# Hybrid block: chunked recurrent mixer, depthwise convolution and gated feed-forward

A Trainium2 kernel in Tile, and a series of changes to it. Each change is traced through the code, then its result is given.

The kernel works on a [1024, 512] activation as 8 channel tiles, and its dense products use weights and inputs split into high and low `F32R` parts, summed in PSUM by `acc3`. For each tile `ct`, the generators `prep`, `values`, `chain` and `taps` build the chunk operands, solve a triangular system per chunk, carry the state over 8 chunks and apply the convolution. The `Weave` class interleaves these generators with dense matmul units while the code is traced; posted events such as `inner`, `solve` and `chain` decide what is traced before what. TensorE does matmuls and transposes, ScalarE the activations and most copies, VectorE the elementwise work and the solve. Tile adds the semaphores and gives out slots, so a single-buffered tag is safe only when the old tile's readers do not depend on work stuck behind the new tile's first write.

## The inputs

The reference program's inputs, by name, type and shape:

~~~text
x: float32 [1, 512, 1024]
pre_mix_norm: float32 [1, 1024]
post_mix_norm: float32 [1, 1024]
pre_ffn_norm: float32 [1, 1024]
post_ffn_norm: float32 [1, 1024]
w_in: float32 [1, 1024, 7168]
mu_rkv: float32 [1, 3, 1024]
mu_wag: float32 [1, 3, 1024]
decay_w0: float32 [1, 1024]
decay_w1: float32 [1, 1024, 64]
decay_w2: float32 [1, 64, 1024]
a_0: float32 [1, 1024]
a_1: float32 [1, 1024, 64]
a_2: float32 [1, 64, 1024]
g_1: float32 [1, 1024, 128]
g_2: float32 [1, 128, 1024]
vres_mu: float32 [0, 1024]
vres_0: float32 [0, 1024]
vres_1: float32 [0, 1024, 32]
vres_2: float32 [0, 32, 1024]
k_k: float32 [1, 1024]
k_a: float32 [1, 1024]
r_k: float32 [1, 16, 64]
gn_w: float32 [1, 1024]
gn_b: float32 [1, 1024]
w_rwkv_out: float32 [1, 1024, 1024]
conv_dw: float32 [1, 31, 1024]
conv_b: float32 [1, 1024]
conv_ln_w: float32 [1, 1024]
conv_ln_b: float32 [1, 1024]
w_conv_out: float32 [1, 1024, 1024]
w_out: float32 [1, 1024, 1024]
ffn_w_gate: float32 [1, 1024, 2816]
ffn_w_up: float32 [1, 1024, 2816]
ffn_w_down: float32 [1, 2816, 1024]
~~~

## The kernel

This version passes the check below. Parts that the changes do not touch are left out, as marked.

~~~python
import heapq
import math
from contextlib import ExitStack
import concourse.bass as bass
import concourse.tile as tile
from concourse import mybir
from concourse._compat import with_exitstack
F32 = mybir.dt.float32
F32R = mybir.dt.float32r
I32 = mybir.dt.int32
AF = mybir.ActivationFunctionType
ALU = mybir.AluOpType
AX = mybir.AxisListType
PSUM = bass.MemoryType.PSUM
P = 128
T = 512
TH = T // 2
D = 1024
NT = D // P
L = 64
NCH = T // L
HD = 64
B32 = 32
FF = 2816
NF = FF // P
KW = 31
WK = 4
WB = 4
NWO = 3
BUFS = (2, 2, 2, 2, 1, 1, 1)
LDT = 9.0
SOLVE = 22.0
TAP = 1.6
HOP = 1.35
WBF = 4
C0 = math.exp(-0.5)
RSQ = float(0x5F3759DF)
RMS_EPS = 1e-6
LN_EPS = 1e-5
GN_EPS = 64e-5
VECS = ["pre_mix_norm", "post_mix_norm", "pre_ffn_norm", "post_ffn_norm",
# ... lines 42 to 44 left out
NV = len(VECS)
WS = 16
C_ID, C_ONE, C_SEL, C_SELV = 0, 128, 128 + WS, 128 + 2 * WS
NC0 = 128 + 3 * WS
C_CEN, C_BO = NC0, NC0 + 128
C_STR, C_INC = NC0 + 256, NC0 + 320
C_EYE, C_RST = NC0 + 384, NC0 + 640
NC = NC0 + 640 + T
# ... lines 53 to 72 left out
def tile_hybrid_block(ctx, tc, xT, cst, prm, dwp, wl1, w2g, w_in, w_ro, w_co, w_o,
                      w_gt, w_up, w_dn, outT):
    nc = tc.nc
    V, G, S = nc.vector, nc.gpsimd, nc.scalar
    class Pinned:
        on, last, t, mode = False, None, 0.0, None
        def _pin(self, i, lhsT, rhs, tr=False):
            if self.on and self.last is not None:
                order(i, self.last)
# ... lines 82 to 88 left out
            if lhsT.dtype == F32R:
                self.t += max(0.112, 0.452e-3 * n)
            elif tr:
                self.t += 0.112
            elif m > 64:
# ... lines 94 to 97 left out
        def matmul(self, out, lhsT, rhs, **k):
            return self._pin(nc.tensor.matmul(out, lhsT=lhsT, rhs=rhs, **k), lhsT, rhs)
        def transpose(self, out, in_, idn):
            return self._pin(nc.tensor.transpose(out, in_, idn), in_, idn, True)
    PE = Pinned()
    def order(later, earlier):
        tc.add_manual_dep(later.ins, earlier.ins.name,
                          mybir.DependencyInfo(mybir.DependencyClass.NoSync,
                                               mybir.DependencyReason.DATA),
                          reason="psum accumulation order")
    cp = ctx.enter_context(tc.tile_pool(name="cp", bufs=1))
    wp = ctx.enter_context(tc.tile_pool(name="wp", bufs=WB))
    tp = ctx.enter_context(tc.tile_pool(name="tp", bufs=1))
    sp = ctx.enter_context(tc.tile_pool(name="sp", bufs=2))
    pd = ctx.enter_context(tc.tile_pool(name="pd", bufs=2, space=PSUM))
    pm = ctx.enter_context(tc.tile_pool(name="pm", bufs=2, space=PSUM))
    pc = ctx.enter_context(tc.tile_pool(name="pc", bufs=1, space=PSUM))
    py = ctx.enter_context(tc.tile_pool(name="py", bufs=1, space=PSUM))
    def tmp(name, tag=None, bufs=1, cols=T):
        return tp.tile([P, cols], F32, tag=tag or name, bufs=bufs, name=name)
    def f(ap):
        return ap.bitcast(F32)
    cs = cp.tile([P, NC], F32, name="cs")
    pr = cp.tile([P, NV * NT], F32, name="pr")
    dw = cp.tile([P, NT * KW], F32, name="dw")
    drv = cp.tile([P, 7 * NT], F32, name="drv")
# ... lines 124 to 132 left out
    reset = cs[:, C_RST:C_RST + T]
    def vec(name, ct, lo=0, hi=P):
        j = VECS.index(name) * NT + ct
        return pr[lo:hi, j:j + 1]
    def vecs(name, n=1):
        j = VECS.index(name) * NT
        return pr[:, j:j + n * NT]
    D_OMR, D_OMK, D_OMV, D_W0H, D_A0H, D_KAH, D_KAO = range(7)
    def der(d, ct):
        return drv[:, d * NT + ct:d * NT + ct + 1]
    E, O = slice(0, 64), slice(64, 128)
    def split(src, hi, lo):
        S.activation(out=hi, in_=src, func=AF.Copy)
        V.tensor_sub(lo, src, f(hi))
    def wload(wap, nk, eng=None):
        wf = wp.tile([P, nk * P], F32, tag="wf", bufs=WBF, name="wf")
        wh = wp.tile([P, nk * P], F32R, tag="wh", name="wh")
        wl = wp.tile([P, nk * P], F32R, tag="wl", name="wl")
        nc.sync.dma_start(out=wf, in_=wap)
        if eng is G:
            S.activation(out=wh, in_=wf, func=AF.Copy)
            S.activation(out=wl, in_=f(wh), func=AF.Copy, scale=-1.0)
            G.dma_start(out=wl, in_=wf, accum_op=ALU.add)
        else:
            split(wf, wh, wl)
        return wh, wl
    def acc3(ps, wh, wl, ks, rh, rl, first, last):
        n = len(ks)
        for j, k in enumerate(ks):
            a, b = wh[:, j * P:(j + 1) * P], wl[:, j * P:(j + 1) * P]
            PE.matmul(ps, lhsT=a, rhs=rh(k), start=first and j == 0, stop=False)
            PE.matmul(ps, lhsT=a, rhs=rl(k), start=False, stop=False)
            PE.matmul(ps, lhsT=b, rhs=rh(k), start=False, stop=last and j == n - 1)
    def dense(wap, rh, rl, eng=None, name="dn"):
        ps = pd.tile([P, T], F32, tag="dn", name=name)
        nk = wap.shape[1] // P
        for k0 in range(0, nk, WK):
            n = min(WK, nk - k0)
            wh, wl = wload(wap[:, k0 * P:(k0 + n) * P], n, eng)
            acc3(ps, wh, wl, range(k0, k0 + n), rh, rl, k0 == 0, k0 + n == nk)
        return ps
    def colstat(dst, src, rhs, blocks=4):
        for b in range(blocks):
            PE.matmul(dst(b), lhsT=src[:, b * P:(b + 1) * P], rhs=rhs, start=True, stop=True)
    def bcast(ps, lhs, blocks=4):
        for b in range(blocks):
            PE.transpose(ps[:, b * P:(b + 1) * P], lhs(b), ident)
    def spread(r8, rx):
        S.activation(out=rx.rearrange("p (a v) -> p a v", v=HD),
                     in_=r8.unsqueeze(2).to_broadcast([P, 8, HD]), func=AF.Copy)
    def rsqrt(v, n):
        y, t, w = (sp.tile([P, n], F32, tag=g_, bufs=2, name=g_) for g_ in ("ry", "rt", "rw"))
        V.tensor_scalar(out=y.bitcast(I32), in0=v.bitcast(I32), scalar1=-0.5, scalar2=RSQ,
                        op0=ALU.mult, op1=ALU.add)
        for _ in range(3):
            V.tensor_mul(t, v, y)
            V.scalar_tensor_tensor(out=w, in0=t, scalar=-0.5, in1=y, op0=ALU.mult, op1=ALU.mult)
            V.scalar_tensor_tensor(out=y, in0=w, scalar=1.5, in1=y, op0=ALU.add, op1=ALU.mult)
        return y
    def rstd_from(red, eps, n):
        a = sp.tile([P, n], F32, tag="st", bufs=6, name="ve")
        V.tensor_scalar_add(a, red, eps)
        b = sp.tile([P, n], F32, tag="st", bufs=6, name="sd")
        S.activation(out=b, in_=a, func=AF.Sqrt)
        r = sp.tile([P, n], F32, tag="st", bufs=6, name="rs")
        V.reciprocal(r, b)
        return r
    def red_rstd(ps_all, eps, blocks=4):
        red = sp.tile([P, blocks], F32, tag="st", bufs=6, name="red")
        V.tensor_reduce(out=red, in_=ps_all[:, :, :, 0], axis=AX.X, op=ALU.add)
        return rstd_from(red, eps, blocks)
    def all_rstd(ps_all, eps, blocks=4):
        r = red_rstd(ps_all, eps, blocks)
        bc = pm.tile([P, blocks * P], F32, tag="sm", name="bc")
        bcast(bc, lambda b: r[:, b:b + 1].to_broadcast([P, P]), blocks)
        return bc
    ctx_h = ExitStack()
    hp = ctx_h.enter_context(tc.tile_pool(name="hp", bufs=1))
    HH = hp.tile([P, NT, T + 2], F32R, tag="s1", name="HH")
    HL = hp.tile([P, NT, T + 2], F32R, tag="s2", name="HL")
# ... lines 213 to 216 left out
    LH = hp.tile([P, T], F32R, tag="LH", name="LH")
    LL = hp.tile([P, T], F32R, tag="LL", name="LL")
    GH = hp.tile([P, T], F32R, tag="GH", name="GH")
    GL = hp.tile([P, T], F32R, tag="GL", name="GL")
    xs = hp.tile([P, NT, T], F32, tag="ca", name="xs")
    wab = hp.tile([P, 4, NT, P], F32, tag="ya", name="wab")
    cpad = []
    for j in range(2):
        t_ = hp.tile([P, KW - 1 + T], F32, tag=f"cpad{j}", bufs=1, name=f"cpad{j}")
# ... lines 226 to 228 left out
    kq = ctx_q.enter_context(tc.tile_pool(name="kq", bufs=1))
    ctx_e = ExitStack()
    ep_ = ctx_e.enter_context(tc.tile_pool(name="early", bufs=1))
    XH = ep_.tile([P, NT, T], F32R, name="XH")
    XL = ep_.tile([P, NT, T], F32R, name="XL")
    first3 = [w_in[NT], w_in[0], w_in[2 * NT]]
    HK = WK * P
# ... lines 236 to 245 left out
    def sumsq(acc, src, first, name):
        if first:
            S.activation(out=acc, in_=src, func=AF.Square)
        else:
            sq = tmp(name, "sq", 2)
            S.activation(out=sq, in_=src, func=AF.Square)
            V.tensor_add(acc, acc, sq)
    ps3 = [p_.tile([P, T], F32, tag=g_, name="dn") for p_, g_ in ((pd, "dn"), (pd, "dn"), (py, "y"))]
# ... lines 254 to 265 left out
    psx = pm.tile([P, 4, 1, WS], F32, tag="sm", name="psx")
    colstat(lambda b: psx[:, b, 0, :], acc, ones)
    bcx = all_rstd(psx, RMS_EPS)
    bx = ep_.tile([P, T], F32, name="bx")
    S.activation(out=bx, in_=bcx, func=AF.Copy)
    def normed():
        for k in range(NT):
            V.scalar_tensor_tensor(out=xs[:, k, :], in0=xs[:, k, :],
                                   scalar=vec("pre_mix_norm", k), in1=bx,
                                   op0=ALU.mult, op1=ALU.mult)
            split(xs[:, k, :], hh(k), hl(k))
# ... lines 277 to 283 left out
    Pbd = []
    kp = None
    acts = {}
    def act(n_):
        if n_ not in acts:
            acts[n_] = hp.tile([P, NT, T], F32, tag=n_, name=n_)
        return acts[n_]
    def load_rest():
        nc.sync.dma_start(out=wab[:, 0], in_=wl1[:, 0:NT * P])
        nc.sync.dma_start(out=wab[:, 1], in_=wl1[:, NT * P:2 * NT * P])
        nc.sync.dma_start(out=cs[:, NC0:], in_=cst[:, NC0:])
        nc.sync.dma_start(out=dw, in_=dwp)
        V.tensor_scalar_mul(dw, dw, 0.5)
    low = {}
    def low_weights(g):
        if g:
            t_ = hp.tile([P, 4, NT, P], F32R, tag="ca", name="wg4")
        else:
            t_ = ep_.tile([P, 4, NT, P], F32R, name="wa4")
        wa = wab[:, g]
        wb = wab[:, 2 + g]
        for (lo, hi, nm) in (((0, 64, "mu_w"), (64, 128, "mu_a")), ((0, 128, "mu_g"),))[g]:
            mu = vecs(nm).unsqueeze(2).to_broadcast([P, NT, hi - lo])
            V.tensor_mul(wb[:, :, lo:hi], wa[:, :, lo:hi], mu)
        V.tensor_sub(wa, wa, wb)
        split(wa, t_[:, 0], t_[:, 1])
        split(wb, t_[:, 2], t_[:, 3])
        low[g] = t_
    def low_rank(g):
        t_ = low[g]
        lo_f = ep_.tile([P, T], F32, name="lo_f")
        pa, pb_ = (pm.tile([P, T], F32, tag=g_, bufs=1, name="lora") for g_ in ("sb", "fi"))
# ... lines 316 to 327 left out
    def low_rank1():
        t_ = low[1]
        d = {}
        def mm(k):
            if k == 0:
                d["ps"] = pd.tile([P, T], F32, tag="dn", name="lora")
            for q, rh, rl in ((0, hh, hl), (2, hhs, hls)):
                acc3(d["ps"], t_[:, q, k, :], t_[:, q + 1, k, :], [k], rh, rl,
                     k + q == 0, k == NT - 1 and q == 2)
            if k == NT - 1:
                lo_f = tmp("lo_f", "th")
                S.activation(out=lo_f, in_=d["ps"], func=AF.Tanh, scale=0.5)
                S.activation(out=lo_f, in_=lo_f, func=AF.Identity, scale=0.5, bias=0.5)
                split(lo_f, GH, GL)
                wv.post("low1")
        wv.items.append(((), lambda: [(lambda eng: None, [lambda k=k: mm(k) for k in range(NT)])]))
    def open_loop():
        nonlocal kp
        ctx_e.close()
        kp = ctx_w.enter_context(tc.tile_pool(name="kp", bufs=2))
        for j in range(2):
            t_ = kp.tile([P, NCH, P], F32, tag=f"Pbd{j}", bufs=1, name=f"Pbd{j}")
            G.memset(t_, 0.0)
            Pbd.append(t_)
    def ktmp(name, bufs=1, cols=T):
        pool = kp if name == "mu_v" else kq
        return pool.tile([P, cols], F32, tag=name, bufs=bufs, name=name)
    def lerp(ps, dmu, nm, ct):
        t_ = ktmp(nm, bufs=2 if nm == "mu_r" else 1)
        S.activation(out=t_, in_=ps, func=AF.Identity, scale=der(dmu, ct))
        V.scalar_tensor_tensor(out=t_[:, 1:T], in0=ps[:, 0:T - 1], scalar=vec(nm, ct),
                               in1=t_[:, 1:T], op0=ALU.mult, op1=ALU.add)
        return t_
    def early(ps):
        t_ = tmp("pu", "sq", 2)
        V.tensor_mul(t_, ps, bx)
        return t_
    def ch3(ap):
        return ap.rearrange("p (c t) -> p c t", c=NCH)
    def low2(ps, h_, l_, X):
        PE.matmul(ps, lhsT=h_, rhs=X, start=True, stop=False)
        PE.matmul(ps, lhsT=l_, rhs=X, start=False, stop=True)
    st = [{} for _ in range(NT)]
    class Weave:
        def __init__(self):
            self.heap, self.seq, self.posted, self.parked = [], 0, {}, {}
            self.items, self.halves, self.loaded, self.fast = [], [], [], True
        def push(self, t, g):
            self.seq += 1
            heapq.heappush(self.heap, (t, self.seq, g))
        def spawn(self, g, lat=0.0):
            self.push(PE.t + lat, g)
        def post(self, ev):
            self.posted[ev] = PE.t
            for lat, g in self.parked.pop(ev, ()):
                self.push(PE.t + lat, g)
        def step(self, g):
            y = next(g, None)
            if y is None:
                return
            if not isinstance(y, tuple):
                self.push(PE.t + y, g)
            elif y[0] in self.posted:
                self.push(max(PE.t, self.posted[y[0]] + y[1]), g)
            else:
                self.parked.setdefault(y[0], []).append((y[1], g))
        def feed(self):
            while len(self.loaded) < WB:
                if not self.halves:
                    i = next((i for i, e in enumerate(self.items)
                              if all(n in self.posted for n in e[0])), None)
                    if i is None:
                        return
                    self.halves += self.items.pop(i)[1]()
                ld, units = self.halves.pop(0)
                ld(G if self.fast else None)
                self.loaded.append([PE.t + LDT, units])
        def run(self):
            while True:
                if self.heap and self.heap[0][0] <= PE.t:
                    self.step(heapq.heappop(self.heap)[2])
                    continue
                self.feed()
                if self.loaded and self.loaded[0][0] <= PE.t:
                    units = self.loaded[0][1]
                    units.pop(0)()
                    if not units:
                        self.loaded.pop(0)
                    continue
                ts = [e[0][0] for e in (self.heap, self.loaded) if e]
                if not ts:
                    break
                PE.t = min(ts)
            assert not self.parked and not self.items, (self.parked.keys(), len(self.items))
    wv = Weave()
    def dense_tile(wap, then, rh=hh, rl=hl, need=(), ev=None):
        d = {}
        def load(k0, eng):
            d[k0] = wload(wap[:, k0 * P:(k0 + WK) * P], WK, eng)
        def mm(k):
            if k == 0:
                d["ps"] = pd.tile([P, T], F32, tag="dn", name="dn")
            wh, wl = d[k // WK * WK]
            cols = slice(k % WK * P, (k % WK + 1) * P)
            acc3(d["ps"], wh[:, cols], wl[:, cols], [k], rh, rl, k == 0, k == NT - 1)
            if k == NT - 1:
                then(d["ps"])
                if ev:
                    wv.post(ev)
        def halves():
            return [(lambda eng, k0=k0: load(k0, eng),
                     [lambda k=k: mm(k) for k in range(k0, k0 + WK)]) for k0 in range(0, NT, WK)]
        wv.items.append((need, halves))
    def low_out(ct, c0, n, nm):
        wf_, wh_, wl_ = (wp.tile([P, n], d_, tag=nm + x_, bufs=1, name=nm + x_)
                         for x_, d_ in (("f", F32), ("h", F32R), ("l", F32R)))
        nc.sync.dma_start(out=wf_, in_=w2g[ct][:, c0:c0 + n])
        split(wf_, wh_, wl_)
        return wh_, wl_
    def lerp_of(key, dmu, nm, ct):
        def then(ps):
            st[ct][key] = lerp(ps, dmu, nm, ct)
        return then
    def prep(ct):
        s_ = st[ct]
        if ct == 0:
            yield "open", 0.0
        else:
            yield ("tr", ct - 1), 0.0
        w2f = wp.tile([P, 2 * P], F32, tag="w2f", bufs=1, name="w2f")
        w2h = wp.tile([P, 2 * P], F32R, tag="w2h", bufs=1, name="w2h")
        nc.sync.dma_start(out=w2f, in_=w2g[ct][:, 0:2 * P])
        S.activation(out=w2h, in_=w2f, func=AF.Copy)
        for R, c in ((E, slice(0, P)), (O, slice(P, 2 * P))):
            V.tensor_sub(w2l[R, c], w2f[R, c], f(w2h[R, c]))
        yield 6.0
        zw = pm.tile([P, T], F32, tag="sm", name="zw")
        low2(zw, w2h[:, 0:P], w2l[:, 0:P], LH)
        cum = ktmp("cum")
        S.activation(out=cum, in_=zw, func=AF.Tanh, scale=0.5, bias=der(D_W0H, ct))
        S.activation(out=cum, in_=cum, func=AF.Identity, scale=0.5, bias=0.5)
        V.tensor_tensor_scan(out=cum, data0=reset, data1=cum, initial=0.0,
                             op0=ALU.mult, op1=ALU.add)
        ep = ktmp("ep", cols=NCH * (L + 1)).rearrange("p (c t) -> p c t", c=NCH)
        G.memset(ep[:, :, 0:1], 1.0)
        S.activation(out=ep[:, :, 1:L + 1], in_=ch3(cum), func=AF.Exp, scale=-C0)
        S.activation(out=cum, in_=cum, func=AF.Exp, scale=C0)
        dL = sp.tile([P, NCH], F32, tag="dL", bufs=3, name="dL")
        V.tensor_copy(out=dL, in_=ep[:, :, L])
        za = pm.tile([P, T], F32, tag="sm", name="za")
        low2(za, w2h[:, P:2 * P], w2l[:, P:2 * P], LL)
        tha = ktmp("tha")
        S.activation(out=tha, in_=za, func=AF.Tanh, scale=0.5, bias=der(D_A0H, ct))
        kf = ktmp("kf")
        S.activation(out=kf, in_=tha, func=AF.Identity, scale=der(D_KAH, ct), bias=der(D_KAO, ct))
        yield ("k", ct), 2.2
        tk = s_["tk"]
        kkn = ktmp("kkn")
        S.activation(out=kkn, in_=tk, func=AF.Square, scale=vec("k_k", ct))
        yield 0.8
        ss = pm.tile([P, 4, WS], F32, tag="sm", name="ss")
        colstat(lambda b: ss[:, b, :], kkn, sel2)
        n0 = sp.tile([P, 8], F32, tag="n0", bufs=1, name="n0")
        V.tensor_scalar_max(n0.rearrange("p (a b) -> p a b", b=2), ss[:, :, 0:2], 1e-24)
        n2 = rsqrt(n0, 8)
        spread(n2, kkn)
        yield 4.2
        bc = pm.tile([P, T], F32, tag="sm", name="bck")
        bcast(bc, lambda b: kkn[:, b * P:(b + 1) * P])
        V.tensor_mul(kf, kf, tk)
        kkn = ktmp("kkn")
        V.scalar_tensor_tensor(out=kkn, in0=tk, scalar=vec("k_k", ct), in1=bc,
                               op0=ALU.mult, op1=ALU.mult)
        V.scalar_tensor_tensor(out=tha, in0=tha, scalar=1.0, in1=kkn, op0=ALU.add, op1=ALU.mult)
        V.tensor_mul(ch3(kkn), ch3(kkn), ep[:, :, 0:L])
        V.scalar_tensor_tensor(out=tha, in0=tha, scalar=-0.5, in1=cum, op0=ALU.mult, op1=ALU.mult)
        V.tensor_mul(cum, kf, cum)
        yield 4.0
        if ct:
            yield ("inner", ct - 1), 0.0
        if ct > 1:
            yield ("chain", ct - 2), 0.0
        AR = kp.tile([P, NCH, 3, L], F32, tag="AR", bufs=BUFS[0], name="AR")
        bk = kp.tile([P, NCH, 2 * L], F32, tag="bk", bufs=1, name="bk")
        for (R, s2, lo) in ((E, 0, 0), (O, 1, L)):
            S.activation(out=AR[R, :, s2, :], in_=ch3(kkn)[R], func=AF.Copy)
            S.activation(out=bk[R, :, lo:lo + L], in_=ch3(tha)[R], func=AF.Copy)
            S.activation(out=bk[R, :, L - lo:2 * L - lo], in_=ch3(cum)[R], func=AF.Copy)
        wv.post(("keys", ct))
        yield 3.0
        bkT = kp.tile([P, NCH, P], F32, tag="bkT", bufs=BUFS[2], name="bkT")
        for hc in range(2):
            ps = pm.tile([P, 4, P], F32, tag="sm", name="tps")
            for c in range(4):
                PE.transpose(ps[:, c, :], bk[:, hc * 4 + c, :], ident)
            S.activation(out=bkT[:, hc * 4:hc * 4 + 4, :], in_=ps, func=AF.Copy)
            yield 0.7
        yield ("r", ct), 1.6
        tr = s_["tr"]
        V.tensor_mul(AR[:, :, 2, :], ch3(tr), ep[:, :, 1:L + 1])
        V.scalar_tensor_tensor(out=tr, in0=tr, scalar=vec("r_k", ct), in1=kf,
                               op0=ALU.mult, op1=ALU.mult)
        wv.post(("tr", ct))
        yield 1.0
        if ct:
            yield ("solve", ct - 1), 0.0
        Mt = kp.tile([P, NCH, L], F32, tag="Mt", bufs=BUFS[4], name="Mt")
        GR = kp.tile([P, NCH, 2, L], F32, tag="GR", bufs=BUFS[1], name="GR")
        sm = lambda rows: m_str[rows].unsqueeze(1).to_broadcast([64, 4, L])
        for hc in range(2):
            for par in range(2):
                cc = slice(hc * 4, hc * 4 + 4)
                R, Q = ((E, O), (O, E))[par]
                ps = pm.tile([P, 4, P], F32, tag="sm", name="gps")
                for c in range(4):
                    PE.matmul(ps[:, c, :], lhsT=bk[R, hc * 4 + c, :],
                              rhs=AR[R, hc * 4 + c, par:3:2 - par, :], start=True, stop=True)
                r0 = R.start
                S.activation(out=Mt[r0:r0 + B32, cc, :], in_=ps[r0:r0 + B32, :, 0:L],
                             func=AF.Copy)
                S.activation(out=Mt[r0 + B32:r0 + L, cc, 0:B32],
                             in_=ps[r0 + B32:r0 + L, :, B32:L], func=AF.Copy)
                V.tensor_mul(AR[Q, cc, par, :], ps[Q, :, 0:L], sm(Q))
                V.tensor_mul(GR[:, cc, par, :], ps[:, :, L:2 * L],
                             m_inc.unsqueeze(1).to_broadcast([P, 4, L]))
            yield 2.0
        s_.update(AR=AR, GR=GR, bkT=bkT, dL=dL)
        wv.post(("inner", ct))
        Mo = kp.tile([P, B32, B32], F32, tag="Mo", bufs=BUFS[6], name="Mo")
        V.transpose(out=Mo.rearrange("p a b -> p (a b)"),
                    in_=Mt[:, :, 0:B32].rearrange("p c t -> p t c").unsqueeze(2)
                    .to_broadcast([P, B32, 4, NCH]))
        Ps = kp.tile([P, B32, 8], F32, tag="Ps", bufs=BUFS[5], name="Ps")
        S.activation(out=Ps.rearrange("p a b -> p (a b)"), in_=eyeP, func=AF.Copy)
        yield 1.5
        for j in range(B32 - 1, 0, -1):
            q0 = j // 4
            n = 8 - q0
            tt = kp.tile([P, j, n], F32, tag="tt", bufs=2, name="tt")
            a_ = V.tensor_mul(tt, Mo[:, j, 0:j].unsqueeze(2).to_broadcast([P, j, n]),
                              Ps[:, j, q0:8].unsqueeze(1).to_broadcast([P, j, n]))
            if tapped[0] is not None:
                order(a_, tapped[0])
            solved[0] = V.tensor_add(Ps[:, 0:j, q0:8], Ps[:, 0:j, q0:8], tt)
            yield SOLVE / B32
        P32 = kp.tile([P, NCH, B32], F32, tag="P32", bufs=1, name="P32")
        V.transpose(out=P32.rearrange("p c (q k) -> p q k c", q=8),
                    in_=Ps.rearrange("p i q -> p q i"))
        P32T = kp.tile([P, NCH, B32], F32, tag="P32T", bufs=1, name="P32T")
        V.transpose(out=P32T.rearrange("p c t -> p (c t)"),
                    in_=P32.rearrange("p c t -> p (c t)"))
        yield 2.0
        Wt = kp.tile([P, NCH, B32], F32, tag="Ps", bufs=1, name="Wt")
        R1 = [slice(h * 64, h * 64 + 32) for h in range(2)]
        R2 = [slice(h * 64 + 32, h * 64 + 64) for h in range(2)]
        ps = pm.tile([P, NCH, B32], F32, tag="sb", bufs=1, name="wps")
        for c in range(NCH):
            for h in range(2):
                PE.matmul(ps[R2[h], c, :], lhsT=Mt[R1[h], c, B32:L], rhs=P32T[R1[h], c, :],
                          start=True, stop=True)
        for h in range(2):
            S.activation(out=Wt[R2[h]], in_=ps[R2[h]], func=AF.Copy)
        pb = Pbd[ct % 2]
        for h in range(2):
            for j, R in enumerate((R1[h], R2[h])):
                S.activation(out=pb[R, :, h * L + j * B32:h * L + (j + 1) * B32], in_=P32[R],
                             func=AF.Copy)
        yield 1.4
        ps = pm.tile([P, NCH, B32], F32, tag="sb", bufs=1, name="xps")
        for c in range(NCH):
            for h in range(2):
                PE.matmul(ps[R1[h], c, :], lhsT=Wt[R2[h], c, :], rhs=P32[R2[h], c, :],
                          start=True, stop=True)
        for h in range(2):
            S.activation(out=pb[R1[h], :, h * L + B32:h * L + L], in_=ps[R1[h]], func=AF.Copy)
        s_["pb"] = pb
        wv.post(("solve", ct))
    def values(ct):
        s_ = st[ct]
        if ct > 1:
            yield ("chain", ct - 2), 0.0
        yield ("v", ct), 1.6
        tv = s_["bv"]
        UV = kp.tile([P, NCH, 2, L], F32, tag="UV", bufs=BUFS[3], name="UV")
        SV = kp.tile([P, NCH, 2, L], F32, tag="SV", bufs=BUFS[3], name="SV")
        ps = pm.tile([P, 4, 2, L], F32, tag="sb", bufs=1, name="vps")
        for b in range(4):
            PE.matmul(ps[:, b], lhsT=tv[:, b * P:(b + 1) * P], rhs=cen, start=True, stop=True)
        for par, Q in ((0, O), (1, E)):
            uv = UV[Q].rearrange("p (b q) h l -> p b q h l", q=2)
            for q, R in enumerate((E, O)):
                S.activation(out=uv[:, :, q, par, :], in_=ps[R, :, par, :], func=AF.Copy)
            nc.sync.dma_start(out=SV[Q, :, par, :], in_=UV[Q, :, par, :])
        G.memset(SV[E, 0, 0, :], 0.0)
        G.memset(SV[O, 0, 1, :], 0.0)
        s_.update(UV=UV, SV=SV)
        yield ("tr", ct), 1.6
        ps = pm.tile([P, T], F32, tag="sb", bufs=1, name="bps")
        PE.matmul(ps, lhsT=bones, rhs=s_["tr"], start=True, stop=True)
        V.tensor_mul(act("ya")[:, ct, :], ps, tv)
        wv.post(("val", ct))
    def chain(ct):
        s_ = st[ct]
        if ct:
            yield ("chain", ct - 1), 0.0
        yield ("val", ct), 2.0
        yield ("solve", ct), 1.4
        AR, GR, UV, SV, pb, bkT, dL = (s_[n] for n in ("AR", "GR", "UV", "SV", "pb", "bkT", "dL"))
        yp = None
        def outputs(cs_):
            seq = []
            for c in cs_:
                if c > 0:
                    seq += [PE.matmul(yp[R, c, :], lhsT=SV[R, c, par, :], rhs=AR[R, c, 2, :],
                                      start=c == 1, stop=False, skip_group_check=True)
                            for par, R in ((0, E), (1, O))]
            for c in cs_:
                for par, R in ((0, E), (1, O)):
                    seq.append(PE.matmul(yp[R, c, :], lhsT=UV[:, c, par, :], rhs=GR[:, c, par, :],
                                         start=False, stop=True, skip_group_check=True))
        for c in range(NCH):
            zt = pc.tile([P, 5, L], F32, tag="ch", name="zt")
            PE.matmul(zt[:, 0:2, :], lhsT=AR[:, c, 0:2, :], rhs=SV[:, c, :, :],
                      start=True, stop=True)
            zs = sp.tile([P, L], F32, tag="zs", name="zs")
            for par, R in ((0, E), (1, O)):
                S.activation(out=zs[R], in_=zt[R, par, :], func=AF.Copy)
            yield HOP
            PE.matmul(zt[:, 2, :], lhsT=pb[:, c, :], rhs=zs, start=True, stop=True)
            for par, R in ((0, E), (1, O)):
                S.activation(out=UV[R, c, par, :], in_=zt[R, 2, :], func=AF.Copy)
            yield HOP
            if c < NCH - 1:
                if c > 0:
                    PE.matmul(zt[:, 3:5, :], lhsT=ident, rhs=SV[:, c, :, :],
# ... lines 663 to 668 left out
            if c == NCH // 2 - 1:
                yp = s_["yp"] = py.tile([P, NCH, L], F32, tag="y", name="yp")
                outputs(range(0, NCH // 2))
            if c < NCH - 1:
                yield HOP
        outputs(range(NCH // 2, NCH))
        wv.post(("chain", ct))
        wv.spawn(finish(ct))
    def finish(ct):
# ... lines 678 to 685 left out
        ss = pm.tile([P, 4, WS], F32, tag="fi", bufs=1, name="ssy")
        colstat(lambda b: ss[:, b, :], sq, sel2v)
        n0 = sp.tile([P, 8], F32, tag="n1", bufs=1, name="n1")
# ... lines 689 to 693 left out
        bc = pm.tile([P, T], F32, tag="fi", bufs=1, name="bcy")
# ... lines 695 to 699 left out
        gp = pm.tile([P, T], F32, tag="fi", bufs=1, name="gp")
# ... lines 701 to 708 left out
        def gate(ps):
            if ct == 0:
                ps = early(ps)
            cv["th"] = tmp("th")
            S.activation(out=cv["th"], in_=ps, func=AF.Tanh, scale=0.5)
        def value(ps):
            if ct == 0:
                ps = early(ps)
            V.scalar_tensor_tensor(out=cb[:, KW - 1:], in0=cv["th"], scalar=1.0,
                                   in1=ps, op0=ALU.add, op1=ALU.mult)
# ... lines 719 to 745 left out
    w2l = cp.tile([P, 2 * P], F32R, name="w2l")
    G.memset(f(w2l), 0.0)
    def begin():
        yield ("cv", 0), 0.0
        open_loop()
        wv.post("open")
        wv.fast = True
        st[0]["bv"] = lerp(early(ps3[2]), D_OMV, "mu_v", 0)
        wv.post(("v", 0))
# ... lines 755 to 760 left out
    lerp_of("tk", D_OMK, "mu_k", 0)(early(ps3[0]))
    lerp_of("tr", D_OMR, "mu_r", 0)(early(ps3[1]))
    normed()
    low_weights(1)
# ... lines 765 to 767 left out
    for ct in range(1, NT):
        dense_tile(w_in[NT + ct], lerp_of("tk", D_OMK, "mu_k", ct), need=(("keys", ct - 1),),
                   ev=("k", ct))
        dense_tile(w_in[ct], lerp_of("tr", D_OMR, "mu_r", ct),
                   need=(("val", ct - 2),) if ct > 1 else (), ev=("r", ct))
        dense_tile(w_in[2 * NT + ct], lerp_of("bv", D_OMV, "mu_v", ct), need=(("val", ct - 1),),
                   ev=("v", ct))
        conv(ct)
    for ct in range(NT):
        for g_ in (prep, values, chain, taps):
            wv.spawn(g_(ct))
    wv.spawn(begin())
    QT = ("mu_k", "kkn", "tha", "cum", "kf", "ep", "mu_r", "mu_r")
    HALF = (slice(0, TH), slice(TH, T))
    def big(pool, tag, name):
        n = NT * (T + 2) if tag in ("s1", "s2") else NT * T
        return pool.tile([P, n], F32R, tag=tag, name=name)
    def wres(wap, hi, lo, j):
        for k0 in range(0, NT, WK):
            c = slice(k0 * P, (k0 + WK) * P)
            o_ = slice(j * D + k0 * P, j * D + (k0 + WK) * P)
            wf = wp.tile([P, WK * P], F32, tag="wf", bufs=WBF, name="wf")
            nc.sync.dma_start(out=wf, in_=wap[:, c])
            split(wf, hi[:, o_], lo[:, o_])
    ctx_m = ExitStack()
    mid = {}
    def middle():
        yield ("chain", NT - 1), 0.0
        ctx_w.close()
        mp = ctx_m.enter_context(tc.tile_pool(name="mp", bufs=1))
        mid["mp"] = mp
        xp = ctx.enter_context(tc.tile_pool(name="xp", bufs=1, side="right"))
        mid["xp"] = xp
        mid["T1"] = mp.tile([P, NT, T], F32, tag="m1", name="T1")
        mid["YH"] = xp.tile([P, NT, T], F32R, tag="x", name="YH")
        mid["YL"] = mp.tile([P, NT, T], F32R, tag="m2", name="YL")
# ... lines 804 to 809 left out
    def gate_c(m, ps):
        mid["SC", m] = kq.tile([P, T], F32, tag=QT[m], bufs=QT.count(QT[m]), name="SC")
        S.activation(out=mid["SC", m], in_=ps, func=AF.Sigmoid)
    def gate_r(m, ps):
        S.activation(out=mid["T1"][:, m, :], in_=ps, func=AF.Sigmoid)
    def out_r(m, ps):
        V.tensor_mul(mid["T1"][:, m, :], mid["T1"][:, m, :], ps)
    def conv_norm():
        yield "mid", 0.0
        ca = act("ca")
        for k in range(NT):
            yield ("taps", k), 0.2
            if k == 1:
                mid["sum"] = mid["mp"].tile([P, T], F32, tag="m3", name="csum")
# ... lines 824 to 826 left out
        psl = pm.tile([P, 4, 1, WS], F32, tag="sm", name="psl")
        colstat(lambda b: psl[:, b, 0, :], mid["sum"], ones)
        mean = sp.tile([P, 4], F32, tag="st", bufs=6, name="mean")
        V.tensor_copy(out=mean, in_=psl[:, :, 0, 0])
        yield 1.0
        bcm = pm.tile([P, T], F32, tag="sm", name="bcm")
# ... lines 833 to 838 left out
        psv = pm.tile([P, 4, 1, WS], F32, tag="sm", name="psv")
# ... lines 840 to 842 left out
        bcv = pm.tile([P, T], F32, tag="sm", name="bc")
        bcast(bcv, lambda b: r[:, b:b + 1].to_broadcast([P, P]))
        CH = hp.tile([P, NT, T], F32R, tag="ya", name="CH")
        CL = mid["mp"].tile([P, NT, T], F32R, tag="m3", name="CL")
# ... lines 847 to 855 left out
    def merge(m, pq):
        if m == 0:
            mid["MH"] = hp.tile([P, NT, T], F32R, tag="ca", name="MH")
            mid["ML"] = mid["mp"].tile([P, NT, T], F32R, tag="m2", name="ML")
        g1 = mid["SC", m]
        V.tensor_mul(g1, g1, pq)
        V.tensor_add(g1, g1, mid["T1"][:, m, :])
        split(g1, mid["MH"][:, m, :], mid["ML"][:, m, :])
    def wres_o():
        yield ("co", NT - NWO - 1), 0.0
        mid["woh"], mid["wol"] = big(hp, "s1", "woh"), big(hp, "s2", "wol")
        for j in range(NWO):
            wres(w_o[NT - NWO + j], mid["woh"], mid["wol"], j)
            yield 5.5
    for m in range(NT):
        dense_tile(w_in[6 * NT + m], lambda ps, m=m: gate_c(m, ps),
                   need=(("inner", NT - 1), ("val", NT - 1)))
    for m in range(NT):
        dense_tile(w_in[5 * NT + m], lambda ps, m=m: gate_r(m, ps), need=("mid",))
# ... lines 875 to 889 left out
    mo = xp.tile([P, NT, T], F32, tag="x", name="mo")
    psn = [p_.tile([P, 2, NWO + 1, WS], F32, tag=g_, name="psn") for p_, g_ in ((pc, "ch"), (pm, "sm"))]
    acc = tmp("acc", "ys")
    def wgu(j):
        return (w_gt, w_up)[j % 2][j // 2]
# ... lines 895 to 901 left out
    def project(j, h):
        c, m = HALF[h], NT - NWO + j
        ps = pd.tile([P, TH], F32, tag="dn", name="wo")
        acc3(ps, mid["woh"][:, j * D:], mid["wol"][:, j * D:], range(NT),
             lambda k: MH[:, k, c], lambda k: ML[:, k, c], True, True)
        S.activation(out=mo[:, m, c], in_=ps, func=AF.Identity, scale=vec("post_mix_norm", m))
        sq = tmp("sqm", "sq", 2)
        S.activation(out=sq[:, 0:TH], in_=ps, func=AF.Square)
        if j == 1 and h == 0:
            colstat(lambda b: psn[b // 2][:, b % 2, NWO, :], acc, ones)
        colstat(lambda b: psn[h][:, b, j, :], sq, ones, 2)
    FHH, FHL = big(hp, "ya", "FHH"), []
    for m in range(NT):
        FHL.append(kq.tile([P, T], F32R, tag=QT[m], bufs=QT.count(QT[m]), name="FHL"))
    fh = lambda k: FHH[:, k * T:(k + 1) * T]
    fl = lambda k: FHL[k]
    xin = [hp.tile([P, T], F32, tag=g_, name="xin") for g_ in ("LH", "LL", "GH", "GL")]
    xin += [hp.tile([P, KW - 1 + T], F32, tag=f"cpad{j}", name="xin") for j in range(2)]
    xin += [mp.tile([P, T], F32, tag="ga", bufs=2, name="xin") for j in range(2)]
    for m in range(NT):
        nc.sync.dma_start(out=xin[m][:, 0:T], in_=xT[m * P:(m + 1) * P, :])
    def residual(m, h, bc):
        c = HALF[h]
        o_, g_ = mo[:, m, c], vec("pre_ffn_norm", m)
        V.tensor_mul(o_, o_, bc)
        V.tensor_add(o_, o_, xin[m][:, c])
        S.activation(out=fh(m)[:, c], in_=o_, func=AF.Identity, scale=g_)
        V.scalar_tensor_tensor(out=fl(m)[:, c], in0=o_, scalar=g_, in1=f(fh(m)[:, c]),
                               op0=ALU.mult, op1=ALU.subtract)
    def first(k, h):
        c = HALF[h]
        for j in range(4):
            w_ = slice(j * D + k * P, j * D + (k + 1) * P)
            acc3(psf[j][:, c], wgh[:, w_], wgl[:, w_], [k], lambda k: fh(k)[:, c],
                 lambda k: fl(k)[:, c], k == 0, k == NT - 1)
# ... lines 937 to 946 left out
    psf = [p_.tile([P, T], F32, tag=g_, bufs=1, name="psf")
# ... lines 948 to 956 left out
    psn2 = pm.tile([P, 4, 1, WS], F32, tag="sm", name="psn2")
# ... lines 958 to 961 left out
    FH = [(hp, "s1"), (hp, "ca"), (mp, "m1")]
    FL = [(hp, "s2"), (mp, "m2"), (mp, "m3")]
    FH, FL = ([big(p_, g_, "FH") for p_, g_ in l_] for l_ in (FH, FL))
    Fh = lambda m: FH[m // NT][:, m % NT * T:(m % NT + 1) * T]
    Fl = lambda m: FL[m // NT][:, m % NT * T:(m % NT + 1) * T]
    for m in range(NF):
        pg = psf[2 * m] if m < 2 else dense(w_gt[m], fh, fl)
        sg = mp.tile([P, T], F32, tag="ga", bufs=2, name="sg")
# ... lines 970 to 975 left out
    dn = hp.tile([P, NT, T], F32, tag="ya", name="dn")
    psn = [p_.tile([P, 2, 2, WS], F32, tag=g_, name="psn3") for p_, g_ in ((pc, "ch"), (py, "y"))]
    acc = tmp("acc", "ys")
    last = []
    def lastw(i):
        if i < 4:
            n = WK
            t_ = [kq.tile([P, WK * P], F32R, tag=QT[2 * i + h], bufs=QT.count(QT[2 * i + h]),
                          name="lw") for h in range(2)]
            wf = wp.tile([P, WK * P], F32, tag="wf", bufs=WBF, name="wf")
            nc.sync.dma_start(out=wf, in_=w_dn[NT - 1][:, i * WK * P:(i + 1) * WK * P])
            split(wf, *t_)
        else:
            n = min(WK, NF - i * WK)
            t_ = wload(w_dn[NT - 1][:, i * WK * P:(i * WK + n) * P], n)
        last.append((n, *t_))
# ... lines 992 to 1000 left out
    for h in range(2):
        c = HALF[h]
        ps = pd.tile([P, TH], F32, tag="dn", name="dn")
# ... lines 1004 to 1020 left out
def _mtiles(w):
    k, m = w.shape
    return w.reshape(k // P, P, m // P, P).transpose(2, 1, 0, 3).reshape(m // P, P, k)
def _cols(v):
    return v.reshape(NT, P).T
# ... lines 1026 to 1057 left out
def kernel(**inputs):
# ... lines 1059 to 1065 left out
    for name, a in _layout(inputs).items():
        arrays[f"in_{name}_dram"] = a
        args.append(nc.dram_tensor(f"in_{name}_dram", a.shape, _mybir.dt.from_np(a.dtype),
                                   kind="ExternalInput").ap())
    out = nc.dram_tensor("out_0_dram", (D, T), F32, kind="ExternalOutput").ap()
# ... lines 1071 to 1075 left out
~~~

## The check

Each version is built for the chip and then run in the instruction-level simulator with its race detector on. The run must end, and the outputs must be finite and agree with the reference within bounds. A version can fail by a data race (a PSUM bank conflict among them), a semaphore race, a deadlock, NaN or inf, wrong values, a read of memory that it has not written, or a refusal by the build. The simulator fills memory that was never written with NaN and refuses most reads of bytes that still belong to an earlier tile. Tile gives a tile its slot at its first write; tiles of one tag take their slots in the order in which the code first writes them, while other ready work may be reordered; a deadlock over slots is found when the kernel is built.

## Change 1, to the kernel above

~~~diff
--- before.py
+++ after.py
@@ -453,7 +453,9 @@
         if ct == 0:
             yield "open", 0.0
         else:
-            yield ("tr", ct - 1), 0.0
+            yield ("inner", ct - 1), 0.0
+        if ct > 1:
+            yield ("chain", ct - 2), 0.0
         w2f = wp.tile([P, 2 * P], F32, tag="w2f", bufs=1, name="w2f")
         w2h = wp.tile([P, 2 * P], F32R, tag="w2h", bufs=1, name="w2h")
         nc.sync.dma_start(out=w2f, in_=w2g[ct][:, 0:2 * P])
@@ -498,23 +500,18 @@
         kkn = ktmp("kkn")
         V.scalar_tensor_tensor(out=kkn, in0=tk, scalar=vec("k_k", ct), in1=bc,
                                op0=ALU.mult, op1=ALU.mult)
+        AR = kp.tile([P, NCH, 3, L], F32, tag="AR", bufs=BUFS[0], name="AR")
+        bk = kp.tile([P, NCH, 2 * L], F32, tag="bk", bufs=1, name="bk")
         V.scalar_tensor_tensor(out=tha, in0=tha, scalar=1.0, in1=kkn, op0=ALU.add, op1=ALU.mult)
         V.tensor_mul(ch3(kkn), ch3(kkn), ep[:, :, 0:L])
         V.scalar_tensor_tensor(out=tha, in0=tha, scalar=-0.5, in1=cum, op0=ALU.mult, op1=ALU.mult)
         V.tensor_mul(cum, kf, cum)
-        yield 4.0
-        if ct:
-            yield ("inner", ct - 1), 0.0
-        if ct > 1:
-            yield ("chain", ct - 2), 0.0
-        AR = kp.tile([P, NCH, 3, L], F32, tag="AR", bufs=BUFS[0], name="AR")
-        bk = kp.tile([P, NCH, 2 * L], F32, tag="bk", bufs=1, name="bk")
         for (R, s2, lo) in ((E, 0, 0), (O, 1, L)):
             S.activation(out=AR[R, :, s2, :], in_=ch3(kkn)[R], func=AF.Copy)
             S.activation(out=bk[R, :, lo:lo + L], in_=ch3(tha)[R], func=AF.Copy)
             S.activation(out=bk[R, :, L - lo:2 * L - lo], in_=ch3(cum)[R], func=AF.Copy)
         wv.post(("keys", ct))
-        yield 3.0
+        yield 6.0
         bkT = kp.tile([P, NCH, P], F32, tag="bkT", bufs=BUFS[2], name="bkT")
         for hc in range(2):
             ps = pm.tile([P, 4, P], F32, tag="sm", name="tps")
@@ -529,8 +526,6 @@
                                op0=ALU.mult, op1=ALU.mult)
         wv.post(("tr", ct))
         yield 1.0
-        if ct:
-            yield ("solve", ct - 1), 0.0
         Mt = kp.tile([P, NCH, L], F32, tag="Mt", bufs=BUFS[4], name="Mt")
         GR = kp.tile([P, NCH, 2, L], F32, tag="GR", bufs=BUFS[1], name="GR")
         sm = lambda rows: m_str[rows].unsqueeze(1).to_broadcast([64, 4, L])
~~~

`prep` takes its `inner` and `chain` waits at the start, loses the `solve` wait before `Mt`, and merges two yields into one of 6.0 after `keys`. Two things are to be checked: whether every read of `Mt` for `ct - 1` is issued before `Mt` for `ct` is first written, and whether `Ps` and `Wt`, sharing one slot, are first written in an order that lets each be released.

`Mt` has one slot. Its last readers for `ct` 0, the `wps` matmuls, come 1.5 + 31 × 0.6875 + 2.0 = 24.8 after `inner` of 0. That event starts `prep(1)`, whose `k` and `r` need nothing later than `keys` of 0; its yields to `Mt` sum to 6.0 + 0.8 + 4.2 + 6.0 + 1.4 + 1.0 = 19.4. The copies into `Mt` of 1 are traced first and need the slot `wps` must free. Two `gps` tiles, read by those copies, keep both `sm` slots; the third, at 21.4, waits. `_pin` chains matmuls by `order(i, self.last)`, so `wps` waits behind it: a closed circle.

`Ps` and `Wt` share tag `Ps`, one slot. By the yields alone `Ps` of 1 comes at 23.4 and `Wt` of 0 at 24.8. In that order `Wt` waits for `Ps` of 1, freed by writing `P32` of 1, whose slot `P32` of 0 keeps until the `xps` matmuls read `Wt` of 0. This second circle is not reached first: `wps` of 0, already stuck, feeds `Wt`.

Verdict: it deadlocks.

Result: the version deadlocked.

~~~text
DeadlockException: Deadlock detected!
Tile xin_7532 (needed by I-7540, InstDMACopy from kernel.py::917) is waiting for a slot of tag 'cpad0' of pool 'hp' (bufs=1); all of that tag's slots are held by cpad0_94.
Tile xin_7533 (needed by I-7541, InstDMACopy from kernel.py::917) is waiting for a slot of tag 'cpad1' of pool 'hp' (bufs=1); all of that tag's slots are held by cpad1_96.
Tile xin_7529 (needed by I-7537, InstDMACopy from kernel.py::917) is waiting for a slot of tag 'LL' of pool 'hp' (bufs=1); all of that tag's slots are held by LL_89.
Tile xin_7528 (needed by I-7536, InstDMACopy from kernel.py::917) is waiting for a slot of tag 'LH' of pool 'hp' (bufs=1); all of that tag's slots are held by LH_88.
[cut]
~~~

## Change 2, to the kernel above

~~~diff
--- before.py
+++ after.py
@@ -498,23 +498,18 @@
         kkn = ktmp("kkn")
         V.scalar_tensor_tensor(out=kkn, in0=tk, scalar=vec("k_k", ct), in1=bc,
                                op0=ALU.mult, op1=ALU.mult)
+        AR = kp.tile([P, NCH, 3, L], F32, tag="AR", bufs=BUFS[0], name="AR")
+        bk = kp.tile([P, NCH, 2 * L], F32, tag="bk", bufs=1, name="bk")
         V.scalar_tensor_tensor(out=tha, in0=tha, scalar=1.0, in1=kkn, op0=ALU.add, op1=ALU.mult)
         V.tensor_mul(ch3(kkn), ch3(kkn), ep[:, :, 0:L])
         V.scalar_tensor_tensor(out=tha, in0=tha, scalar=-0.5, in1=cum, op0=ALU.mult, op1=ALU.mult)
         V.tensor_mul(cum, kf, cum)
-        yield 4.0
-        if ct:
-            yield ("inner", ct - 1), 0.0
-        if ct > 1:
-            yield ("chain", ct - 2), 0.0
-        AR = kp.tile([P, NCH, 3, L], F32, tag="AR", bufs=BUFS[0], name="AR")
-        bk = kp.tile([P, NCH, 2 * L], F32, tag="bk", bufs=1, name="bk")
         for (R, s2, lo) in ((E, 0, 0), (O, 1, L)):
             S.activation(out=AR[R, :, s2, :], in_=ch3(kkn)[R], func=AF.Copy)
             S.activation(out=bk[R, :, lo:lo + L], in_=ch3(tha)[R], func=AF.Copy)
             S.activation(out=bk[R, :, L - lo:2 * L - lo], in_=ch3(cum)[R], func=AF.Copy)
         wv.post(("keys", ct))
-        yield 3.0
+        yield 6.0
         bkT = kp.tile([P, NCH, P], F32, tag="bkT", bufs=BUFS[2], name="bkT")
         for hc in range(2):
             ps = pm.tile([P, 4, P], F32, tag="sm", name="tps")
~~~

`prep` still starts on `tr` of `ct - 1`, but creates and fills `AR` and `bk` without waiting for `inner` or `chain`, with a 6.0 yield after `keys`. Two things are to be checked: whether the `gps` matmuls of `ct - 1` are issued before the single-buffered `bk` is refilled, and whether `chain(ct - 2)` has issued its last read of `AR` before that slot is rewritten.

`bk` has one slot, last read by the `gps` matmuls. Those of `ct` 1 stand behind `yield ("solve", ct - 1), 0.0`, while `prep(2)` starts at `tr` of 1, posted before that wait. No wait ahead of the copies names `inner` of 1, so no event orders these matmuls before the refill; only the slot holds it back.

`AR` has two slots, so `AR` of 2 needs the slot of 0, read up to the last `outputs` of `chain(0)`. Counted from `tr` of 0, `solve` of 0 comes at 5.0 + 26.2 = 31.2, and `chain(0)` ends 1.4 + 23 × 1.35 later, near 63.7. By their yields, `prep(2)` reaches `AR` at 18.4 + 11.0 = 29.4 its two `tps` tiles at 35.4 and 36.1, and `prep(3)` reaches `zw` at 36.8 + 6.0 = 42.8 and its `colstat` on `kkn` at 43.6.

`bkT` has two slots as well, and `chain(0)` takes `bkT` of 0 (its reads are among the lines left out), so `bkT` of 2 waits for `chain(0)` too. The two `tps` tiles of 2 are read by the copies into it and keep both `sm` slots, so `zw` of 3 gets none. The remaining matmuls of `chain(0)` stand behind `zw` of 3, because `_pin` applies `order(i, self.last)`. The circle is closed. `AR` of 2 closes another: the `colstat` of 3 needs the one `kkn` slot, which `kkn` of 2 keeps until it is copied into `AR` of 2.

Verdict: it deadlocks.

Result: the version deadlocked.

~~~text
DeadlockException: Deadlock detected!
Tile xin_7556 (needed by I-7564, InstDMACopy from kernel.py::917) is waiting for a slot of tag 'cpad0' of pool 'hp' (bufs=1); all of that tag's slots are held by cpad0_94.
Tile xin_7557 (needed by I-7565, InstDMACopy from kernel.py::917) is waiting for a slot of tag 'cpad1' of pool 'hp' (bufs=1); all of that tag's slots are held by cpad1_96.
Tile xin_7553 (needed by I-7561, InstDMACopy from kernel.py::917) is waiting for a slot of tag 'LL' of pool 'hp' (bufs=1); all of that tag's slots are held by LL_89.
Tile xin_7552 (needed by I-7560, InstDMACopy from kernel.py::917) is waiting for a slot of tag 'LH' of pool 'hp' (bufs=1); all of that tag's slots are held by LH_88.
[cut]
~~~

## Change 3, to the kernel above

~~~diff
--- before.py
+++ after.py
@@ -453,7 +453,9 @@
         if ct == 0:
             yield "open", 0.0
         else:
-            yield ("tr", ct - 1), 0.0
+            yield ("inner", ct - 1), 0.0
+        if ct > 1:
+            yield ("chain", ct - 2), 0.0
         w2f = wp.tile([P, 2 * P], F32, tag="w2f", bufs=1, name="w2f")
         w2h = wp.tile([P, 2 * P], F32R, tag="w2h", bufs=1, name="w2h")
         nc.sync.dma_start(out=w2f, in_=w2g[ct][:, 0:2 * P])
@@ -498,23 +500,18 @@
         kkn = ktmp("kkn")
         V.scalar_tensor_tensor(out=kkn, in0=tk, scalar=vec("k_k", ct), in1=bc,
                                op0=ALU.mult, op1=ALU.mult)
+        AR = kp.tile([P, NCH, 3, L], F32, tag="AR", bufs=BUFS[0], name="AR")
+        bk = kp.tile([P, NCH, 2 * L], F32, tag="bk", bufs=1, name="bk")
         V.scalar_tensor_tensor(out=tha, in0=tha, scalar=1.0, in1=kkn, op0=ALU.add, op1=ALU.mult)
         V.tensor_mul(ch3(kkn), ch3(kkn), ep[:, :, 0:L])
         V.scalar_tensor_tensor(out=tha, in0=tha, scalar=-0.5, in1=cum, op0=ALU.mult, op1=ALU.mult)
         V.tensor_mul(cum, kf, cum)
-        yield 4.0
-        if ct:
-            yield ("inner", ct - 1), 0.0
-        if ct > 1:
-            yield ("chain", ct - 2), 0.0
-        AR = kp.tile([P, NCH, 3, L], F32, tag="AR", bufs=BUFS[0], name="AR")
-        bk = kp.tile([P, NCH, 2 * L], F32, tag="bk", bufs=1, name="bk")
         for (R, s2, lo) in ((E, 0, 0), (O, 1, L)):
             S.activation(out=AR[R, :, s2, :], in_=ch3(kkn)[R], func=AF.Copy)
             S.activation(out=bk[R, :, lo:lo + L], in_=ch3(tha)[R], func=AF.Copy)
             S.activation(out=bk[R, :, L - lo:2 * L - lo], in_=ch3(cum)[R], func=AF.Copy)
         wv.post(("keys", ct))
-        yield 3.0
+        yield 6.0
         bkT = kp.tile([P, NCH, P], F32, tag="bkT", bufs=BUFS[2], name="bkT")
         for hc in range(2):
             ps = pm.tile([P, 4, P], F32, tag="sm", name="tps")
~~~

`prep` now waits for `inner` of `ct - 1` and `chain` of `ct - 2` before its first load, keeps the `solve` wait before `Mt`, and yields 6.0 after `keys`. Two things are to be checked: whether the early waits cover every reader of the `AR` and `bk` slots being refilled, and whether the awaited events can all be posted without progress from the waiting `prep`.

`AR` has two slots, so `AR` of `ct` takes that of `ct - 2`. Its readers are the `gps` matmuls, the `zt` matmuls with `lhsT=AR[:, c, 0:2, :]` and `outputs`; the last `outputs` call stands directly before `wv.post(("chain", ct))`. `bk` has one slot, read by the `tps` transposes and the `gps` matmuls, all ahead of `wv.post(("inner", ct))`. With both events awaited before the first load, every reader is traced before the copies, so the copies wait only on earlier work.

`inner` of `ct - 1` comes from `prep(ct - 1)`, which waits for `k` and `r` of `ct - 1`, for `inner` and `solve` of `ct - 2` and for `chain` of `ct - 3`. `chain(ct - 2)` waits for `val` and `solve` of `ct - 2` and for `chain` of `ct - 3`. The dense items behind these need `keys` or `val` of smaller indices. Each event has an index below `ct`, so `prep(ct)` never waits on itself.

The kept `solve` wait puts the `wps` reads of the old `Mt`, and `Wt` in the slot of `Ps`, ahead of their successors. The 6.0 yield only sets when the transposes and the lines after them are traced.

Verdict: it passes the check.

Result: the version passed the check.
